# A change to a kernel

A Trainium2 kernel in Tile. Each change is traced through the code before it is run; then its result is given, and at the end why.

## The inputs

From the reference program:

~~~python
D_MODEL = 1024
BATCH = 1
SEQ = 1024
DEPTH = 1
D_SSM = 1024
D_ATTN = 1024
D_MIX = D_SSM + D_ATTN
SSM_HEAD_DIM = 64
SSM_HEADS = D_SSM // SSM_HEAD_DIM
SSM_GROUPS = 2
SSM_HPG = SSM_HEADS // SSM_GROUPS
D_STATE = 128
D_CONV = 5
CHUNK = 128
CONV_CH = D_SSM + 2 * SSM_GROUPS * D_STATE
ATTN_HEAD_DIM = 64
ATTN_HEADS = D_ATTN // ATTN_HEAD_DIM
KV_HEADS = 4
Q_PER_KV = ATTN_HEADS // KV_HEADS
WINDOW = 128
BLK = 128
NUM_BUCKETS = 32
MAX_DISTANCE = 128
MAX_EXACT = 8
EPS = 1e-6
NEG_INF = -1e30
PROJ_SIZES = [
    D_SSM,
    CONV_CH,
    2 * SSM_HEADS,
    ATTN_HEADS * ATTN_HEAD_DIM,
    KV_HEADS * ATTN_HEAD_DIM,
    KV_HEADS * ATTN_HEAD_DIM,
    D_ATTN,
]
D_PROJ = int(sum(PROJ_SIZES))
PROJ_SPLITS = [int(s) for s in np.cumsum(PROJ_SIZES)[:-1]]
kernel_name = "hymba_ssd_swa_bidir_layer"
_drawn_inputs = setup_inputs
def setup_inputs(seed: int = 0) -> dict:
    key = jax.random.key(seed)
    ks = jax.random.split(key, 16)
    f32 = jnp.float32
    x = jax.random.normal(ks[0], (BATCH, SEQ, D_MODEL), f32)
    norm_in_g = 1.0 + 0.02 * jax.random.normal(ks[1], (D_MODEL,), f32)
    w_in = jax.random.normal(ks[2], (D_MODEL, D_PROJ), f32) * D_MODEL ** -0.5
    conv_w = jax.random.normal(ks[3], (D_CONV, CONV_CH), f32) * D_CONV ** -0.5
    conv_b = 0.02 * jax.random.normal(ks[4], (CONV_CH,), f32)
    dt0 = jnp.exp(jax.random.uniform(ks[5], (2, SSM_HEADS), f32,
                                     math.log(1e-3), math.log(1e-1)))
    dt_bias = dt0 + jnp.log(-jnp.expm1(-dt0))
    a_log = jnp.log(jax.random.uniform(ks[6], (2, SSM_HEADS), f32, 1.0, 16.0))
    d_skip = 1.0 + 0.1 * jax.random.normal(ks[7], (SSM_HEADS,), f32)
    ssd_norm_g = 1.0 + 0.02 * jax.random.normal(ks[8], (D_SSM,), f32)
    rel_bias = 0.1 * jax.random.normal(ks[9], (NUM_BUCKETS, ATTN_HEADS), f32)
    sink = 0.5 * jax.random.normal(ks[10], (ATTN_HEADS,), f32)
    attn_norm_g = 1.0 + 0.02 * jax.random.normal(ks[11], (D_ATTN,), f32)
    w_out = jax.random.normal(ks[12], (DEPTH, D_MIX, D_MODEL), f32) * D_MIX ** -0.5
    final_norm_g = 1.0 + 0.02 * jax.random.normal(ks[13], (D_MODEL,), f32)
    return {"x": x, "norm_in_g": norm_in_g, "w_in": w_in, "conv_w": conv_w,
            "conv_b": conv_b, "dt_bias": dt_bias, "a_log": a_log, "d_skip": d_skip,
            "ssd_norm_g": ssd_norm_g, "rel_bias": rel_bias, "sink": sink,
            "attn_norm_g": attn_norm_g, "w_out": w_out, "final_norm_g": final_norm_g}
def setup_inputs(seed=0):
    import zlib
    import numpy as np
    out = dict(_drawn_inputs(seed))
    spreads = {}
    factors = {'conv_b': 3.514,
     'ssd_norm_g': 6.181,
     'sink': 8.0,
     'attn_norm_g': 5.653,
     'final_norm_g': 2.738}
    for name, (base, spread) in spreads.items():
        noise = np.random.default_rng([zlib.crc32(name.encode()), seed]).standard_normal(out[name].shape)
        drawn = base * np.exp(spread * noise) if base else spread * noise
        out[name] = __import__('jax').numpy.asarray(drawn.astype(out[name].dtype))
    for name, factor in factors.items():
        out[name] = (out[name] * factor).astype(out[name].dtype)
    return out
~~~

## The kernel

This version passes the check below.

~~~python
from contextlib import ExitStack
import numpy as np
import concourse.bass as bass
import concourse.tile as tile
from concourse import bass_utils, mybir
from concourse.masks import make_identity
from concourse._compat import with_exitstack
F32 = mybir.dt.float32
F32R = mybir.dt.float32r
AF = mybir.ActivationFunctionType
ALU = mybir.AluOpType
PSUM = bass.MemoryType.PSUM
P = 128
S = 1024
D = 1024
NSB = S // P
NKB = D // P
H2 = S // 2
NG = 2
HPG = 8
NH = 16
NKV = 4
EPS = 1e-6
NEG = -1e30
XBC0, Z0, Q0, K0, GA0 = 0, 12, 20, 28, 30
NBLK = 38
@with_exitstack
def kernel_body(
    ctx: ExitStack,
    tc: tile.TileContext,
    x: bass.AP,
    w_blk: bass.AP,
    w_vdt: bass.AP,
    w_out: bass.AP,
    prm: bass.AP,
    dt_bias: bass.AP,
    a_log: bass.AP,
    d_skip: bass.AP,
    sink: bass.AP,
    rel_bias: bass.AP,
    fin_g: bass.AP,
    c_tri: bass.AP,
    c_hot: bass.AP,
    out: bass.AP,
    dbg=None,
):
    nc = tc.nc
    V, A, G, T = nc.vector, nc.scalar, nc.gpsimd, nc.tensor
    def scratch(name, shape, dt):
        if dbg is not None and name in dbg:
            return dbg[name]
        return tc.dram_tile(shape, dt, name=name)
    cs_d = scratch("cs_d", [2, P, P], F32)
    vec_d = scratch("vec_d", [NH, 512], F32)
    rep_d = scratch("rep_d", [NH, P, 512], F32)
    z_d = scratch("z_d", [8, P, S], F32)
    ga_d = scratch("ga_d", [8, P, S], F32)
    q_d = scratch("q_d", [2, NKV, 64, 16, 4, 64], F32)
    k_d = scratch("k_d", [2, NKV, 64, S], F32)
    v_d = scratch("v_d", [NKV, NSB, P, P], F32)
    yb_d = scratch("yb_d", [NG, NSB, P, 512], F32)
    y_d = scratch("y_d", [2, NSB, P, NG, 512], F32)
    rd_d = scratch("rd_d", [NKV, 2, 16, P], F32)
    o_d = scratch("o_d", [2, NSB, P, 8, P], F32)
    def pool(stack, name, bufs=1, **kw):
        return stack.enter_context(
            tc.tile_pool(name=name, bufs=bufs, reuse_waits="tile", **kw))
    const = pool(ctx, "const", side="left")
    psum = pool(ctx, "psum", space=PSUM)
    def bank(tag):
        return psum.tile([P, 512], F32, tag=tag, name=tag,
                         bufs={"mm": 3, "t": 2, "s": 2, "y": 1}[tag])
    prm_sb = const.tile([P, 96], F32, name="prm_sb")
    nc.sync.dma_start(out=prm_sb, in_=prm)
    g_in = prm_sb[:, 0:8]
    ssd_g = prm_sb[:, 80:88]
    att_g = prm_sb[:, 88:96]
    ident = const.tile([P, P], F32, name="ident")
    make_identity(nc, ident)
    nhalf = const.tile([P, 16], F32, name="nhalf")
    G.memset(nhalf, -0.5)
    ones = const.tile([P, P], F32, name="ones")
    G.memset(ones, 1.0)
    cw = prm_sb[:, 8:80]
    V.tensor_scalar(out=cw, in0=cw, scalar1=0.5, scalar2=None, op0=ALU.mult)
    dt = const.tile([P, 2, NSB, NH], F32, name="dt")
    cst = const.tile([P, 2, NSB, NH], F32, name="cst")
    ecs = const.tile([P, 2, NSB, NH], F32, name="ecs")
    wst = const.tile([P, 2, NSB, NH], F32, name="wst")
    dec = const.tile([P, 2, NSB, NH], F32, name="dec")
    ssq = const.tile([P, NG, NSB], F32, name="ssq")
    snk = const.tile([P, NH // 2], F32, name="snk")
    for a in range(2):
        r = sink[a:a + 1]
        nc.sync.dma_start(out=snk[a * 64:(a + 1) * 64],
                          in_=bass.AP(tensor=r.tensor, offset=r.offset, ap=[[0, 64], [2, NH // 2]]))
    nsnk = const.tile([P, NH // 2], F32, name="nsnk")
    V.tensor_scalar(out=nsnk, in0=snk, scalar1=-1.0, scalar2=None, op0=ALU.mult)
    def rsqrt(dst, src, scale, eps):
        n = src.shape[1]
        V.tensor_scalar(out=dst, in0=src, scalar1=scale, scalar2=eps, op0=ALU.mult, op1=ALU.add)
        G.tensor_tensor(out=dst, in0=dst, in1=nhalf[:, 0:n], op=ALU.pow)
    pa = ctx.enter_context(ExitStack())
    hp = pool(pa, "hp", side="left")
    wp = pool(pa, "wp", bufs=2, side="left")
    hhi = [hp.tile([P, NKB, H2], F32R, name=f"hhi{i}") for i in range(2)]
    hlo = [hp.tile([P, NKB, H2], F32R, name=f"hlo{i}") for i in range(2)]
    nsplit = [0]
    def load_split(src, shape, wpool, tag="w", eng=None):
        raw = wpool.tile(shape, F32, tag=tag + "raw", name=tag + "raw")
        nc.sync.dma_start(out=raw, in_=src)
        hi = wpool.tile(shape, F32R, tag=tag + "hi", name=tag + "hi")
        lo = wpool.tile(shape, F32R, tag=tag + "lo", name=tag + "lo")
        A.activation(out=hi, in_=raw, func=AF.Copy)
        nsplit[0] += 1
        eng = eng or (G if nsplit[0] % 3 == 0 else V)
        eng.tensor_tensor(out=lo, in0=raw, in1=hi.bitcast(F32), op=ALU.subtract)
        return hi, lo
    def proj_half(ws, sh):
        hi, lo = ws
        ps = bank("mm")
        n = 0
        for kb in range(NKB):
            for l, r in ((hi, hhi), (hi, hlo), (lo, hhi)):
                T.matmul(ps, lhsT=l[:, kb, :], rhs=r[sh][:, kb, :],
                         start=(n == 0), stop=(n == 3 * NKB - 1))
                n += 1
        return ps
    def proj_T(blk):
        if blk in early:
            yield from enumerate(early.pop(blk))
        else:
            ws = load_split(w_blk[blk], [P, NKB, P], wp)
            for sh in range(2):
                yield sh, proj_half(ws, sh)
    ev = pool(pa, "ev", bufs=2, side="left")
    cpc = ctx.enter_context(ExitStack())
    cp = pool(cpc, "cp", bufs=2, side="left")
    ssd = ctx.enter_context(ExitStack())
    gp = pool(ssd, "gp", side="right")
    def group_tiles():
        return (gp.tile([P, S], F32, tag="BT", name="BT"), gp.tile([P, S], F32, tag="CT", name="CT"),
                gp.tile([P, NSB, P], F32, tag="Bk", name="Bk"), gp.tile([P, NSB, 512], F32, tag="xk", name="xk"))
    tiles = group_tiles()
    s1c = ExitStack()
    s1 = pool(s1c, "s1", side="right")
    pre, early = {}, {}
    xts = [cp.tile([P, S + 4], F32, tag="pad", name="xt0")[:, 0:D]]
    xts += [tiles[3][:, 2 * i:2 * i + 2, :].rearrange("p b e -> p (b e)") for i in range(4)]
    xts += [tiles[2].rearrange("p b e -> p (b e)"), tiles[1], tiles[0]]
    for sb, xt in enumerate(xts):
        nc.sync.dma_start(out=xt, in_=x[sb * P:(sb + 1) * P, :])
        if sb == 3:
            pre[XBC0 + 8] = load_split(w_blk[XBC0 + 8], [P, NKB, P], wp, eng=G)
        if sb == 5:
            pre[XBC0 + 10] = load_split(w_blk[XBC0 + 10], [P, NKB, P], wp, eng=G)
    whi, wlo = load_split(w_vdt, [P, NKB, 288], s1, tag="wv", eng=G)
    for sh in range(2):
        banks = [bank(t) for t in (("mm", "mm", "mm", "t", "t", "s", "s", "y") if sh == 0 else "tstsytst")]
        for j, xt in enumerate(xts[4 * sh:4 * sh + 4]):
            junk = cp.tile([P, D], F32, tag="acc", name="junk")
            ss = s1.tile([P, 1], F32, tag="ss", name="ss", bufs=8)
            A.activation(out=junk, in_=xt, func=AF.Square, accum_out=ss)
            rs = s1.tile([P, 1], F32, tag="rs", name="rs", bufs=8)
            rsqrt(rs, ss, 1.0 / D, EPS)
            V.tensor_scalar(out=xt, in0=xt, scalar1=rs, scalar2=None, op0=ALU.mult)
            if sh == 0:
                for kb in range(NKB):
                    T.transpose(banks[kb][:, j * P:(j + 1) * P], xt[:, kb * P:(kb + 1) * P], ident)
        for kb in range(NKB):
            ps = banks[kb]
            if sh == 1:
                for j in range(4):
                    T.transpose(ps[:, j * P:(j + 1) * P], xts[4 * sh + j][:, kb * P:(kb + 1) * P], ident)
            A.activation(out=hhi[sh][:, kb, :], in_=ps, func=AF.Copy, scale=g_in[:, kb:kb + 1])
            V.scalar_tensor_tensor(out=hlo[sh][:, kb, :], in0=ps, scalar=g_in[:, kb:kb + 1],
                                   in1=hhi[sh][:, kb, :].bitcast(F32),
                                   op0=ALU.mult, op1=ALU.subtract)
        for blk, ws in pre.items():
            early.setdefault(blk, []).append(proj_half(ws, sh))
    dsb = gp.tile([P, NH], F32, name="dsb")
    nc.sync.dma_start(out=dsb, in_=bass.AP(tensor=d_skip.tensor, offset=d_skip.offset, ap=[[0, P], [1, NH]]))
    msk = gp.tile([P, 2, P], F32, name="msk")
    nc.sync.dma_start(out=msk, in_=c_tri)
    def conv(blk, dst):
        pad = cp.tile([P, S + 4], F32, tag="pad", name="pad")
        G.memset(pad[:, 0:2], 0.0)
        G.memset(pad[:, S + 2:S + 4], 0.0)
        for sh, ps in proj_T(XBC0 + blk):
            A.activation(out=pad[:, 2 + sh * H2:2 + (sh + 1) * H2], in_=ps, func=AF.Copy)
        acc = cp.tile([P, S], F32, tag="acc", name="acc")
        A.activation(out=acc, in_=pad[:, 0:S], func=AF.Identity,
                     scale=cw[:, blk * 6:blk * 6 + 1], bias=cw[:, blk * 6 + 5:blk * 6 + 6])
        for k in range(1, 5):
            V.scalar_tensor_tensor(out=acc, in0=pad[:, k:k + S], scalar=cw[:, blk * 6 + k:blk * 6 + k + 1],
                                   in1=acc, op0=ALU.mult, op1=ALU.add)
        th = pad[:, 0:S]
        A.activation(out=th, in_=acc, func=AF.Tanh)
        V.scalar_tensor_tensor(out=dst, in0=th, scalar=1.0, in1=acc, op0=ALU.add, op1=ALU.mult)
    def to_tokens(src, dst):
        for sh in range(2):
            ps = bank("t")
            for j in range(4):
                c = sh * 4 + j
                T.transpose(ps[:, j * P:(j + 1) * P], src[:, c * P:(c + 1) * P], ident)
            A.activation(out=dst[:, sh * 4:(sh + 1) * 4, :],
                         in_=ps.rearrange("p (c e) -> p c e", c=4), func=AF.Copy)
    def conv_bc(g, BT, CT, Bk):
        conv(8 + g, BT)
        to_tokens(BT, Bk)
        conv(10 + g, CT)
    conv_bc(0, *tiles[:3])
    with s1c:
        dtb = s1.tile([P, 32], F32, name="dtb")
        nc.sync.dma_start(out=dtb, in_=bass.AP(tensor=dt_bias.tensor, offset=dt_bias.offset, ap=[[0, P], [1, 32]]))
        Ab = s1.tile([P, 32], F32, name="Ab")
        nc.sync.dma_start(out=Ab, in_=bass.AP(tensor=a_log.tensor, offset=a_log.offset, ap=[[0, P], [1, 32]]))
        A.activation(out=Ab, in_=Ab, func=AF.Exp)
        tri = s1.tile([P, 2, P], F32, name="tri")
        nc.sync.dma_start(out=tri, in_=c_tri)
        dtr = s1.tile([P, NSB, 32], F32, name="dtr")
        for sb in range(NSB):
            sh, j = divmod(sb, 4)
            ps = bank("mm")
            n = 0
            for kb in range(NKB):
                for l, r in ((hhi, whi), (hlo, whi), (hhi, wlo)):
                    T.matmul(ps[:, 0:288], lhsT=l[sh][:, kb, j * P:(j + 1) * P], rhs=r[:, kb, :],
                             start=(n == 0), stop=(n == 3 * NKB - 1))
                    n += 1
            V.tensor_tensor(out=dtr[:, sb, :], in0=ps[:, 0:32], in1=dtb, op=ALU.add)
            vt = s1.tile([P, NKV, 2, 64], F32R, tag="vt", name="vt", bufs=2)
            pv = ps[:, 32:288].rearrange("p (k d) -> p k d", k=NKV)
            A.activation(out=vt[:, :, 0, :], in_=pv, func=AF.Copy)
            V.tensor_tensor(out=vt[:, :, 1, :], in0=pv, in1=vt[:, :, 0, :].bitcast(F32), op=ALU.subtract)
            nc.sync.dma_start(out=v_d[:, sb].rearrange("k t c -> t k c"),
                              in_=vt.bitcast(F32).rearrange("p k a d -> p k (a d)"))
        u = dtr.rearrange("p c k -> p (c k)")
        t1 = s1.tile([P, 256], F32, name="t1")
        t2 = s1.tile([P, 256], F32, name="t2")
        t3 = s1.tile([P, 256], F32, name="t3")
        V.scalar_tensor_tensor(out=t1, in0=u, scalar=-1.0, in1=u, op0=ALU.mult, op1=ALU.max)
        A.activation(out=t1, in_=t1, func=AF.Exp, scale=-1.0)
        V.tensor_scalar(out=t2, in0=t1, scalar1=2.0, scalar2=None, op0=ALU.add)
        V.reciprocal(out=t2, in_=t2)
        V.tensor_tensor(out=t1, in0=t1, in1=t2, op=ALU.mult)
        V.tensor_tensor(out=t2, in0=t1, in1=t1, op=ALU.mult)
        V.tensor_scalar(out=t3, in0=t2, scalar1=1.0 / 17, scalar2=None, op0=ALU.mult)
        for k in (15, 13, 11, 9, 7, 5, 3):
            V.scalar_tensor_tensor(out=t3, in0=t3, scalar=1.0 / k, in1=t2, op0=ALU.add, op1=ALU.mult)
        V.scalar_tensor_tensor(out=t3, in0=t3, scalar=1.0, in1=t1, op0=ALU.add, op1=ALU.mult)
        V.tensor_scalar(out=t2, in0=u, scalar1=0.0, scalar2=None, op0=ALU.max)
        av = s1.tile([P, 2, NSB, NH], F32, name="av")
        t3v = t3.rearrange("p (c k) -> p c k", k=32)
        t2v = t2.rearrange("p (c k) -> p c k", k=32)
        for d in range(2):
            V.scalar_tensor_tensor(out=dt[:, d], in0=t3v[:, :, d * NH:(d + 1) * NH], scalar=2.0,
                                   in1=t2v[:, :, d * NH:(d + 1) * NH], op0=ALU.mult, op1=ALU.add)
            V.scalar_tensor_tensor(
                out=av[:, d], in0=dt[:, d], scalar=-1.0,
                in1=Ab[:, d * NH:(d + 1) * NH].unsqueeze(1).broadcast_to([P, NSB, NH]),
                op0=ALU.mult, op1=ALU.mult)
        ps = bank("t")
        for d in range(2):
            T.matmul(ps[:, d * P:(d + 1) * P], lhsT=av[:, d].rearrange("p c h -> p (c h)"),
                     rhs=tri[:, d, :], start=True, stop=True)
        csT = s1.tile([P, 2, P], F32, name="csT")
        V.tensor_copy(csT, ps[:, 0:256].rearrange("p (d l) -> p d l", d=2))
        nc.sync.dma_start(out=cs_d.rearrange("d c l -> c d l"), in_=csT)
        ps = bank("t")
        for d in range(2):
            T.transpose(ps[:, d * P:(d + 1) * P], csT[:, d, :], ident)
        cf = cst.rearrange("p d c h -> p (d c h)")
        V.tensor_copy(cf, ps[:, 0:256])
        A.activation(out=ecs.rearrange("p d c h -> p (d c h)"), in_=cf, func=AF.Exp)
        ps = bank("t")
        T.matmul(ps[:, 0:256], lhsT=ones, rhs=av.rearrange("p d c h -> p (d c h)"), start=True, stop=True)
        A.activation(out=dec.rearrange("p d c h -> p (d c h)"), in_=ps[:, 0:256], func=AF.Exp)
        V.tensor_tensor(out=t1, in0=ps[:, 0:256], in1=cf, op=ALU.subtract)
        A.activation(out=t1, in_=t1, func=AF.Exp)
        V.tensor_tensor(out=wst.rearrange("p d c h -> p (d c h)"), in0=t1,
                        in1=dt.rearrange("p d c h -> p (d c h)"), op=ALU.mult)
        rb = s1.tile([64, NH], F32, name="rb")
        G.memset(rb, NEG)
        nc.sync.dma_start(out=rb[0:32], in_=rel_bias)
        hot = s1.tile([33, 512], F32, name="hot")
        nc.sync.dma_start(out=hot, in_=c_hot)
        ps = bank("t")
        T.matmul(ps[0:NH, :], lhsT=rb[0:33, :], rhs=hot, start=True, stop=True)
        vec = s1.tile([NH, 512], F32, name="vec")
        V.tensor_copy(vec, ps[0:NH, :])
        nc.sync.dma_start(out=vec_d, in_=vec)
        for kv in range(NKV):
            r = vec_d[4 * kv:4 * kv + 4, :]
            nc.sync.dma_start(out=rep_d[4 * kv:4 * kv + 4],
                              in_=bass.AP(tensor=r.tensor, offset=r.offset, ap=[[512, 4], [0, P], [1, 512]]))
    def fill_gate(blk, dst):
        for sh, ps in proj_T(blk):
            th = ev.tile([P, H2], F32, tag="hi", name="gth")
            A.activation(out=th, in_=ps, func=AF.Tanh, scale=0.5)
            zt = ev.tile([P, H2], F32, tag="lo", name="gz")
            V.scalar_tensor_tensor(out=zt, in0=th, scalar=1.0, in1=ps, op0=ALU.add, op1=ALU.mult)
            nc.sync.dma_start(out=dst[:, sh * H2:(sh + 1) * H2], in_=zt)
            yield
    def fill_qk(blk, store, scale):
        for sh, ps in proj_T(blk):
            hi = ev.tile([P, H2], F32R, tag="hi", name="qhi")
            lo = ev.tile([P, H2], F32R, tag="lo", name="qlo")
            A.activation(out=hi, in_=ps, func=AF.Copy, scale=scale)
            V.scalar_tensor_tensor(out=lo, in0=ps, scalar=scale, in1=hi.bitcast(F32),
                                   op0=ALU.mult, op1=ALU.subtract)
            for i, t in enumerate((hi.bitcast(F32), lo.bitcast(F32))):
                store(i, sh, t)
            yield
    def store_k(b):
        def store(i, sh, t):
            nc.sync.dma_start(out=k_d[i, 2 * b:2 * b + 2].rearrange("h d s -> (h d) s")[:, sh * H2:(sh + 1) * H2], in_=t)
        return store
    def store_q(b):
        def store(i, sh, t):
            for j in range(2):
                nc.sync.dma_start(out=q_d[i, b // 2, :, 8 * sh:8 * sh + 8, 2 * (b % 2) + j, :],
                                  in_=t[j * 64:(j + 1) * 64, :].rearrange("d (c q) -> d c q", q=64))
        return store
    PRE, RATE0, RATE1 = 12, 1, 1.2
    fillers = [(fill_gate, (Z0 + b, z_d[b])) for b in range(8)]
    for b in range(2):
        fillers.append((fill_qk, (K0 + b, store_k(b), 1.0)))
    for b in range(0, 8, 2):
        fillers += [(fill_qk, (Q0 + c, store_q(c), 0.125)) for c in (b, b + 1)]
        fillers += [(fill_gate, (GA0 + c, ga_d[c])) for c in (b, b + 1)]
    halves_left = (None for f, a in fillers for _ in f(*a))
    RATES = (1, 1, 1, 1)
    credit = [0]
    def fill(rate):
        credit[0] += rate
        while credit[0] >= 1:
            next(halves_left)
            credit[0] -= 1
    sp = pool(ssd, "sp", bufs=2, side="right")
    def hb(t, d, c, g):
        return t[:, d, c, g * HPG:(g + 1) * HPG]
    def bc(t, n):
        return t.unsqueeze(2).broadcast_to([P, HPG, n])
    def v3(t):
        return t.rearrange("p (h d) -> p h d", h=HPG)
    for g in range(NG):
        if g > 0:
            tiles = group_tiles()
            conv_bc(g, *tiles[:3])
        BT, CT, Bk, xk = tiles
        for b in range(4):
            cv = cp.tile([P, S], F32, tag="acc", name="cv")
            conv(4 * g + b, cv)
            to_tokens(cv, xk[:, :, b * P:(b + 1) * P])
        def weighted(c, d):
            xd = sp.tile([P, 512], F32, tag="xd", name="xd")
            G.tensor_tensor(out=v3(xd), in0=v3(xk[:, c, :]), in1=bc(hb(wst, d, c, g), 64), op=ALU.mult)
            return xd
        def advance(Sold, c, d):
            ps = bank("s")
            T.matmul(ps, lhsT=Bk[:, c, :], rhs=weighted(c, d), start=True, stop=True)
            Sn = sp.tile([P, 512], F32, tag=f"S{d}", name=f"S{d}")
            if Sold is None:
                A.activation(out=Sn, in_=ps, func=AF.Copy)
            else:
                G.tensor_tensor(out=v3(Sn), in0=v3(Sold), in1=bc(hb(dec, d, c, g), 64), op=ALU.mult)
                V.tensor_tensor(out=Sn, in0=Sn, in1=ps, op=ALU.add)
            return Sn
        def y_off(Sx, c, d, dst):
            ps = bank("s")
            T.matmul(ps, lhsT=CT[:, c * P:(c + 1) * P], rhs=Sx, start=True, stop=True)
            V.tensor_tensor(out=v3(dst), in0=v3(ps), in1=bc(hb(ecs, d, c, g), 64), op=ALU.mult)
        Sb = None
        for c in range(NSB - 1, -1, -1):
            yb = sp.tile([P, 512], F32, tag="yb", name="yb")
            G.tensor_tensor(out=v3(yb), in0=v3(xk[:, c, :]),
                            in1=bc(dsb[:, g * HPG:(g + 1) * HPG], 64), op=ALU.mult)
            if Sb is not None:
                yo = sp.tile([P, 512], F32, tag="yo", name="yo", bufs=1)
                y_off(Sb, c, 1, yo)
                G.tensor_tensor(out=yb, in0=yb, in1=yo, op=ALU.add)
            nc.sync.dma_start(out=yb_d[g, c], in_=yb)
            if c > 0:
                Sb = advance(Sb, c, 1)
            fill(RATES[2 * g])
        Sf = None
        def scores(c):
            cb = []
            for d in range(2):
                t = sp.tile([P, HPG, P], F32, tag=f"cb{d}", name=f"cb{d}", bufs=1 + d)
                r = cs_d[d, c * NH + g * HPG:c * NH + (g + 1) * HPG, :]
                nc.sync.dma_start(out=t, in_=bass.AP(tensor=r.tensor, offset=r.offset,
                                                     ap=[[0, P], [P, HPG], [1, P]]))
                cb.append(t)
            ps = bank("t")
            T.matmul(ps[:, 0:P], lhsT=BT[:, c * P:(c + 1) * P], rhs=CT[:, c * P:(c + 1) * P],
                     start=True, stop=True)
            CB = sp.tile([P, 2, P], F32, tag="CB", name="CB")
            for d in range(2):
                V.tensor_tensor(out=CB[:, d, :], in0=ps[:, 0:P], in1=msk[:, d, :], op=ALU.mult)
            E = sp.tile([P, HPG, P], F32, tag="E", name="E")
            G.tensor_tensor(out=E, in0=cb[0], in1=bc(hb(cst, 0, c, g), P), op=ALU.subtract)
            M = sp.tile([P, HPG, P], F32, tag="M", name="M")
            G.tensor_tensor(out=M, in0=CB[:, 0, :].unsqueeze(1).broadcast_to([P, HPG, P]),
                            in1=bc(hb(dt, 0, c, g), P), op=ALU.mult)
            for h in range(HPG):
                hh = g * HPG + h
                V.scalar_tensor_tensor(out=E[:, h, :], in0=cb[1][:, h, :], scalar=cst[:, 1, c, hh:hh + 1],
                                       in1=E[:, h, :], op0=ALU.subtract, op1=ALU.min)
                V.scalar_tensor_tensor(out=M[:, h, :], in0=CB[:, 1, :], scalar=dt[:, 1, c, hh:hh + 1],
                                       in1=M[:, h, :], op0=ALU.mult, op1=ALU.add)
            A.activation(out=E, in_=E, func=AF.Exp)
            V.tensor_tensor(out=M, in0=M, in1=E, op=ALU.mult)
            return M
        sqs = sp.tile([P, NSB, P], F32, tag="sqs", name="sqs", bufs=1)
        Mn = scores(0)
        for c in range(NSB):
            M = Mn
            if c < NSB - 1:
                Mn = scores(c + 1)
            yb = sp.tile([P, 512], F32, tag="yb", name="yb")
            nc.sync.dma_start(out=yb, in_=yb_d[g, c])
            if Sf is not None:
                yo = sp.tile([P, 512], F32, tag="yo", name="yo", bufs=1)
                y_off(Sf, c, 0, yo)
                G.tensor_tensor(out=yb, in0=yb, in1=yo, op=ALU.add)
            py = bank("y")
            for h in range(HPG):
                T.matmul(py[:, h * 64:(h + 1) * 64], lhsT=M[:, h, :],
                         rhs=xk[:, c, h * 64:(h + 1) * 64], start=True, stop=True)
            V.tensor_tensor(out=yb, in0=py, in1=yb, op=ALU.add)
            if c < NSB - 1:
                Sf = advance(Sf, c, 0)
            zt = sp.tile([P, 4, P], F32, tag="zt", name="zt", bufs=1)
            nc.sync.dma_start(out=zt, in_=z_d[g * 4:(g + 1) * 4, :, c * P:(c + 1) * P].rearrange("b p s -> p b s"))
            ps = bank("t")
            for b in range(4):
                T.transpose(ps[:, b * P:(b + 1) * P], yb[:, b * P:(b + 1) * P], ident)
            yg = sp.tile([P, 512], F32, tag="yg", name="yg", bufs=1)
            V.tensor_tensor(out=yg, in0=ps, in1=zt.rearrange("p b s -> p (b s)"), op=ALU.mult)
            yh = sp.tile([P, 512], F32R, tag="yh", name="yh", bufs=1)
            yl = sp.tile([P, 512], F32R, tag="yl", name="yl", bufs=1)
            A.activation(out=yh, in_=yg, func=AF.Copy)
            V.tensor_tensor(out=yl, in0=yg, in1=yh.bitcast(F32), op=ALU.subtract)
            nc.sync.dma_start(out=y_d[0, c, :, g, :], in_=yh.bitcast(F32))
            nc.sync.dma_start(out=y_d[1, c, :, g, :], in_=yl.bitcast(F32))
            A.activation(out=yg, in_=yg, func=AF.Square)
            G.tensor_tensor(out=yg[:, 0:256], in0=yg[:, 0:256], in1=yg[:, 256:512], op=ALU.add)
            G.tensor_tensor(out=sqs[:, c, :], in0=yg[:, 0:P], in1=yg[:, P:256], op=ALU.add)
            fill(RATES[2 * g + 1])
        ps = bank("t")
        for c in range(NSB):
            T.matmul(ps[:, c:c + 1], lhsT=sqs[:, c, :], rhs=ones[:, 0:1], start=True, stop=True)
        V.tensor_copy(ssq[:, g, :], ps[:, 0:NSB])
    ssd.close()
    rs_s = const.tile([P, NG, NSB], F32, name="rs_s")
    rsqrt(rs_s.rearrange("p g c -> p (g c)"), ssq.rearrange("p g c -> p (g c)"), 1.0 / 512, 4 * EPS)
    def load_raw(rp, kb):
        raw = rp.tile([P, D], F32, tag="oraw", name="oraw", bufs=2)
        nc.sync.dma_start(out=raw, in_=w_out[kb * P:(kb + 1) * P, :])
        return raw
    def split_wout(wo, raw, gain, eng=V):
        hi = wo.tile([P, D], F32R, tag="ohi", name="ohi", bufs=6)
        lo = wo.tile([P, D], F32R, tag="olo", name="olo", bufs=6)
        A.activation(out=hi, in_=raw, func=AF.Copy, scale=gain)
        eng.scalar_tensor_tensor(out=lo, in0=raw, scalar=gain, in1=hi.bitcast(F32),
                               op0=ALU.mult, op1=ALU.subtract)
        return hi, lo
    def load_y(yp, src, n):
        r = []
        for hl in range(2):
            t = yp.tile([P, n * P], F32R, tag=f"y{hl}", name=f"y{hl}")
            nc.sync.dma_start(out=t.bitcast(F32), in_=src[hl])
            r.append(t)
        return r
    def oproj(ps, y, ws, dh):
        n = 0
        last = 3 * len(ws) - 1
        for kb, (hi, lo) in enumerate(ws):
            for l, r in ((y[0], hi), (y[1], hi), (y[0], lo)):
                T.matmul(ps, lhsT=l[:, kb * P:(kb + 1) * P], rhs=r[:, dh * 512:(dh + 1) * 512],
                         start=(n == 0), stop=(n == last))
                n += 1
    accs = []
    SWITCH = 9
    ONPOOL = ()
    SPLIT1 = (6, 9, 11, 13)
    def out_units(wo):
        raws = [load_raw(wo, kb) for kb in range(2)]
        def weight(kb):
            raw = raws.pop(0)
            w = split_wout(wo, raw, ssd_g[:, kb:kb + 1], G if kb in ONPOOL else V)
            if kb + 2 < 8:
                raws.append(load_raw(wo, kb + 2))
            return w
        def load(g, sb):
            return load_y(wo, [y_d[hl, sb, :, g, :] for hl in range(2)], 4)
        ws = [[weight(kb) for kb in range(4)], []]
        todo = [(g, sb) for g in range(NG) for sb in range(NSB)]
        nxt = load(*todo[0])
        yield
        n = 0
        for i, (g, sb) in enumerate(todo):
            y, nxt = nxt, load(*todo[i + 1]) if i + 1 < len(todo) else None
            if g == 0:
                accs.append(wo.tile([P, D], F32, tag="acc", name="acc", bufs=NSB))
                nc.sync.dma_start(out=accs[sb], in_=x[sb * P:(sb + 1) * P, :])
            while g == 1 and len(ws[1]) < 4:
                ws[1].append(weight(4 + len(ws[1])))
            for dh in range(2):
                ps = bank("mm")
                oproj(ps, y, ws[g], dh)
                a = accs[sb][:, dh * 512:(dh + 1) * 512]
                V.scalar_tensor_tensor(out=a, in0=ps, scalar=rs_s[:, g, sb:sb + 1], in1=a,
                                       op0=ALU.mult, op1=ALU.add)
                if n in SPLIT1:
                    ws[1].append(weight(4 + len(ws[1])))
                n += 1
                yield
    cpc.close()
    fill(PRE)
    atc = ctx.enter_context(ExitStack())
    sqp = pool(ctx, "sqp", side="right")
    sqa = sqp.tile([P, NSB, P], F32, name="sqa")
    at = pool(atc, "at", bufs=2, side="right")
    def load_kv(kv):
        khh = at.tile([P, S], F32R, tag="khh", name="khh")
        kll = at.tile([P, S], F32R, tag="kll", name="kll")
        for t, hl in ((khh, 0), (kll, 1)):
            for half in range(2):
                nc.sync.dma_start(out=t[half * 64:(half + 1) * 64, :].bitcast(F32), in_=k_d[hl, kv])
        vt = at.tile([P, NSB, P], F32R, tag="vt", name="vt")
        nc.sync.dma_start(out=vt.bitcast(F32), in_=v_d[kv].rearrange("b t c -> t b c"))
        bias = at.tile([P, 2, 448], F32, tag="bias", name="bias")
        for h in range(4):
            r = rep_d[kv * 4 + h, 0:1, 63:511]
            nc.sync.dma_start(out=bias[(h % 2) * 64:(h % 2 + 1) * 64, h // 2, :],
                              in_=bass.AP(tensor=r.tensor, offset=r.offset, ap=[[511, 64], [1, 448]]))
        return khh, kll, vt, bias
    kvs = {}
    lgs = [at.tile([P, 2, 2, 384], F32, name=f"lg{i}", bufs=1) for i in range(2)]
    for t in lgs:
        G.memset(t[:, :, 0, 320:384], 0.0)
        G.memset(t[:, :, 1, 0:64], 0.0)
    def window(qb):
        T0, T1 = max(qb - 1, 0), min(qb + 2, NSB)
        return T0, T1 - T0, (T0 - (qb - 1)) * P
    halves = {}
    def half_tiles(kv, hf):
        sm = sqp.tile([P, 16], F32, tag="sm", name="sm", bufs=2)
        og = sqp.tile([P, 2, H2], F32, tag="og", name="og", bufs=2)
        return sm, og
    def softmax(kv, qb):
        if kv not in kvs:
            kvs[kv] = load_kv(kv)
        khh, kll, vt, bias = kvs[kv]
        qt = at.tile([P, 2, 4, 64], F32R, tag="qt", name="qt", bufs=3)
        for hl in range(2):
            nc.sync.dma_start(out=qt[hl * 64:(hl + 1) * 64].bitcast(F32), in_=q_d[hl, kv, :, 2 * qb:2 * qb + 2])
        lg = lgs[(kv * NSB + qb) % 2]
        nm = at.tile([P, 4], F32, tag="nm", name="nm", bufs=3)
        if qb % 4 == 0:
            halves[kv, qb // 4] = half_tiles(kv, qb // 4)
        smh = halves[kv, qb // 4][0].rearrange("p (b c s) -> p b c s", b=2, c=4)
        sm = smh[:, :, qb % 4, :]
        for hp in range(2):
            sk = slice(2 * kv + hp, 2 * kv + hp + 1)
            for sub in range(2):
                k = 2 * hp + sub
                c0, c1 = ((128, 384) if qb == 0 else (0, 256) if qb == NSB - 1 else
                          (64 * sub, 64 * sub + 320))
                N, b0, k0 = c1 - c0, 64 + c0 - 64 * sub, (qb - 1) * P + c0
                ps = bank("s")
                for i, kt in enumerate((khh, kll)):
                    T.matmul(ps[:, 0:N], lhsT=qt[:, sub, 2 * hp:2 * hp + 2, :],
                             rhs=kt[:, k0:k0 + N], start=(i == 0), stop=(i == 1))
                l = lg[:, hp, sub, c0:c1]
                V.tensor_tensor_reduce(out=l, in0=ps[:, 0:N], in1=bias[:, hp, b0:b0 + N],
                                       scale=-1.0, scalar=nsnk[:, sk], op0=ALU.add, op1=ALU.min,
                                       accum_out=nm[:, k:k + 1])
                A.activation(out=l, in_=l, func=AF.Exp, scale=-1.0,
                             bias=nm[:, k:k + 1], accum_out=sm[:, hp, sub:sub + 1])
        n2 = nm.rearrange("p (b s) -> p b s", b=2)
        V.tensor_tensor(out=n2, in0=n2, in1=snk[:, 2 * kv:2 * kv + 2].unsqueeze(2).broadcast_to([P, 2, 2]),
                        op=ALU.add)
        A.activation(out=nm, in_=nm, func=AF.Exp)
        V.tensor_tensor(out=sm, in0=sm, in1=n2, op=ALU.add)
        V.reciprocal(out=sm, in_=sm)
        return lg
    def weigh(kv, qb, lg):
        vt = kvs[kv][2]
        T0, nt, bo = window(qb)
        po = bank("y")
        def pv(i, ph, pl):
            for j, r in enumerate((ph, pl)):
                ins = T.matmul(po, lhsT=vt[:, T0 + i, :], rhs=r,
                               start=(i == 0 and j == 0), stop=(i == nt - 1 and j == 1))
            return ins
        prev = None
        for i in range(nt):
            ps = bank("t")
            for k in range(4):
                T.transpose(ps[:, k * P:(k + 1) * P], lg[:, k // 2, k % 2, bo + i * P:bo + (i + 1) * P], ident)
            ph = at.tile([P, 512], F32R, tag="ph", name="ph", bufs=3)
            pl = at.tile([P, 512], F32R, tag="pl", name="pl", bufs=3)
            A.activation(out=ph, in_=ps, func=AF.Copy)
            V.tensor_tensor(out=pl, in0=ps, in1=ph.bitcast(F32), op=ALU.subtract)
            if prev is not None:
                pv(*prev)
            prev = (i, ph, pl)
        last = pv(*prev)
        pov = po.rearrange("p (b s a q) -> p b s a q", b=2, s=2, a=2)
        c = qb % 4
        og = halves[kv, qb // 4][1][:, :, c * P:(c + 1) * P].rearrange("p b (s q) -> p b s q", s=2)
        A.activation(out=og[0:64], in_=pov[64:128, :, :, 0, :], func=AF.Copy)
        A.activation(out=og[64:128], in_=pov[0:64, :, :, 1, :], func=AF.Copy)
        V.tensor_tensor(out=og[0:64], in0=pov[0:64, :, :, 0, :], in1=og[0:64], op=ALU.add)
        V.tensor_tensor(out=og[64:128], in0=pov[64:128, :, :, 1, :], in1=og[64:128], op=ALU.add)
        return last
    def gate(kv, hf):
        sm, og = halves[kv, hf]
        gt = sqp.tile([P, 2, H2], F32, tag="gt", name="gt")
        nc.sync.dma_start(out=gt, in_=ga_d[2 * kv:2 * kv + 2, :, hf * H2:(hf + 1) * H2].rearrange("b p s -> p b s"))
        ps = bank("t")
        T.transpose(ps[0:16, 0:P], sm, ident)
        rdt = sqp.tile([16, P], F32, tag="rdt", name="rdt")
        A.activation(out=rdt, in_=ps[0:16, 0:P], func=AF.Copy)
        nc.sync.dma_start(out=rd_d[kv, hf], in_=rdt)
        rdb = sqp.tile([P, 2, H2], F32, tag="rdb", name="rdb")
        for a in range(2):
            r = rd_d[kv, hf, 0:1, a * 64:a * 64 + 64]
            nc.sync.dma_start(out=rdb[a * 64:(a + 1) * 64].rearrange("p j (c q) -> p (j c) q", c=8),
                              in_=bass.AP(tensor=r.tensor, offset=r.offset, ap=[[0, 64], [P, 16], [1, 64]]))
        G.tensor_tensor(out=gt, in0=gt, in1=rdb, op=ALU.mult)
        G.tensor_tensor(out=og, in0=og, in1=gt, op=ALU.mult)
        G.tensor_tensor(out=gt, in0=og, in1=og, op=ALU.mult)
        sq = sqa[:, 4 * hf:4 * hf + 4, :].rearrange("p c s -> p (c s)")
        if kv == 0:
            G.tensor_tensor(out=sq, in0=gt[:, 0, :], in1=gt[:, 1, :], op=ALU.add)
        else:
            G.tensor_tensor(out=sq, in0=sq, in1=gt[:, 0, :], op=ALU.add)
            G.tensor_tensor(out=sq, in0=sq, in1=gt[:, 1, :], op=ALU.add)
        oh = sqp.tile([P, 2, H2], F32R, tag="oh", name="oh")
        G.tensor_copy(oh, og)
        G.tensor_tensor(out=og, in0=og, in1=oh.bitcast(F32), op=ALU.subtract)
        return kv, hf, oh, og
    def store_o(kv, hf, oh, og):
        for hl, t in enumerate((oh.bitcast(F32), og)):
            for j in range(2):
                nc.sync.dma_start(out=o_d[hl, 4 * hf:4 * hf + 4, :, 2 * kv + j, :].rearrange("c p s -> p c s"),
                                  in_=t[:, j, :].rearrange("p (c s) -> p c s", c=4))
    steps = [(kv, qb) for kv in range(NKV) for qb in range(NSB)]
    lg = softmax(*steps[0])
    units = halves_left
    per, credit, last = RATE0, 0, None
    for n, st in enumerate(steps):
        cur = lg
        if n + 1 < len(steps):
            lg = softmax(*steps[n + 1])
        before = last
        last = weigh(*st, cur)
        if st[1] % 4 == 3:
            res = gate(st[0], st[1] // 4)
            if n < len(steps) - 1:
                store_o(*res)
        if n == SWITCH:
            for _ in halves_left:
                pass
            pa.close()
            wo = pool(ctx, "wo", bufs=2, side="left")
            units, per, credit = out_units(wo), RATE1, 0
        with ExitStack() as order:
            if before is not None:
                order.enter_context(tc.issue_after(before.ins))
            credit += per
            while credit >= 1:
                next(units, None)
                credit -= 1
    for _ in units:
        pass
    rs_a = const.tile([P, NSB], F32, name="rs_a")
    def rs_half(hf):
        ps = bank("t")
        for j in range(4):
            T.matmul(ps[:, j:j + 1], lhsT=sqa[:, 4 * hf + j, :], rhs=ones[:, 0:1], start=True, stop=True)
        rsqrt(rs_a[:, 4 * hf:4 * hf + 4], ps[:, 0:4], 1.0 / D, 4 * EPS)
    wsa = [split_wout(wo, load_raw(wo, 8 + kb), att_g[:, kb:kb + 1]) for kb in range(2)]
    rs_half(0)
    atc.close()
    fp = pool(ctx, "fp", bufs=2, side="right")
    wsa += [split_wout(fp, load_raw(fp, 8 + kb), att_g[:, kb:kb + 1]) for kb in range(2, 8)]
    fg = fp.tile([P, D], F32, name="fg", bufs=1)
    nc.sync.dma_start(out=fg, in_=bass.AP(tensor=fin_g.tensor, offset=fin_g.offset, ap=[[0, P], [1, D]]))
    for sb in range(NSB):
        if sb == 1:
            store_o(*res)
        if sb == 4:
            rs_half(1)
        y = load_y(fp, [o_d[hl, sb].rearrange("p b s -> p (b s)") for hl in range(2)], 8)
        fin = accs[sb]
        if sb < NSB - 1:
            cuts = [(0, 0, 512), (1, 0, 512)]
        else:
            cuts = [(0, 0, 512), (1, 0, 256), (1, 256, 512)]
        ss = fp.tile([P, 3], F32, tag="fss", name="fss")
        for i, (dh, c0, c1) in enumerate(cuts):
            if c0 == 0:
                ps = bank("mm")
                oproj(ps, y, wsa, dh)
            a = fin[:, dh * 512 + c0:dh * 512 + c1]
            V.scalar_tensor_tensor(out=a, in0=ps[:, c0:c1], scalar=rs_a[:, sb:sb + 1], in1=a,
                                   op0=ALU.mult, op1=ALU.add)
            sq = fp.tile([P, 512], F32, tag="fsq", name="fsq")
            A.activation(out=sq[:, 0:c1 - c0], in_=a, func=AF.Square, accum_out=ss[:, i:i + 1])
        rs = fp.tile([P, 1], F32, tag="frs", name="frs")
        V.tensor_tensor(out=rs, in0=ss[:, 0:1], in1=ss[:, 1:2], op=ALU.add)
        if sb < NSB - 1:
            rsqrt(rs, rs, 1.0 / D, EPS)
            V.scalar_tensor_tensor(out=fin, in0=fin, scalar=rs, in1=fg, op0=ALU.mult, op1=ALU.mult)
            nc.sync.dma_start(out=out[sb * P:(sb + 1) * P, :], in_=fin)
        else:
            V.tensor_tensor(out=rs, in0=rs, in1=ss[:, 2:3], op=ALU.add)
            rsqrt(rs, rs, 1.0 / D, EPS)
            for eng, c0, c1 in ((G, 0, 512), (V, 512, 768), (V, 768, D)):
                eng.tensor_tensor(out=fin[:, c0:c1], in0=fin[:, c0:c1], in1=fg[:, c0:c1], op=ALU.mult)
            V.tensor_scalar(out=fin[:, 512:D], in0=fin[:, 512:D], scalar1=rs, scalar2=None, op0=ALU.mult)
            nc.sync.dma_start(out=out[sb * P:(sb + 1) * P, 512:D], in_=fin[:, 512:D])
            A.activation(out=fin[:, 0:512], in_=fin[:, 0:512], func=AF.Copy, scale=rs)
            nc.scalar.dma_start(out=out[sb * P:(sb + 1) * P, 0:512], in_=fin[:, 0:512])
def _constants():
    tri = np.zeros((P, 2, P), np.float32)
    j = np.arange(P)
    tri[:, 0, :] = j[:, None] <= j[None, :]
    tri[:, 1, :] = j[:, None] >= j[None, :]
    steps = np.array([1, 2, 3, 4, 5, 6, 7, 8, 12, 16, 23, 32, 46, 64, 91])
    hot = np.zeros((33, 512), np.float32)
    for i in range(511):
        rel = i - 255
        n = abs(rel)
        row = 32 if n > 128 else int((steps <= n).sum()) + (16 if rel > 0 else 0)
        hot[row, i] = 1.0
    return tri, hot
def _layout(inputs):
    w = np.asarray(inputs["w_in"])
    cols = lambda a, n: w[:, a:a + n]
    blk = np.concatenate([cols(1024, 1536), cols(0, 1024), cols(2592, 1024), cols(3616, 256), cols(4128, 1024)], 1)
    blk = np.ascontiguousarray(blk.reshape(NKB, P, NBLK, P).transpose(2, 1, 0, 3))
    vdt = np.concatenate([cols(2560, 32), cols(3872, 256)], 1)
    vdt = np.ascontiguousarray(vdt.reshape(NKB, P, 288).transpose(1, 0, 2))
    pk = lambda n: np.asarray(inputs[n]).reshape(-1, P).T
    cwb = np.concatenate([np.asarray(inputs["conv_w"]), np.asarray(inputs["conv_b"])[None]], 0)
    cwb = cwb.reshape(6, 12, P).transpose(2, 1, 0).reshape(P, 72)
    prm = np.ascontiguousarray(np.concatenate([pk("norm_in_g"), cwb, pk("ssd_norm_g"), pk("attn_norm_g")], 1))
    tri, hot = _constants()
    c = lambda n: np.ascontiguousarray(np.asarray(inputs[n]))
    return {
        "x": c("x").reshape(S, D), "w_blk": blk, "w_vdt": vdt, "w_out": c("w_out").reshape(2 * D, D),
        "prm": prm, "dt_bias": c("dt_bias"), "a_log": c("a_log"), "d_skip": c("d_skip"), "sink": c("sink"),
        "rel_bias": c("rel_bias"), "fin_g": c("final_norm_g"), "c_tri": tri, "c_hot": hot,
    }
def kernel(**inputs):
    import concourse.bacc as _bacc
    import concourse.tile as _tile
    from concourse import mybir as _mybir
    from concourse.bass_utils import run_bass_kernel_spmd as _run
    nc = _bacc.Bacc("TRN2", target_bir_lowering=False, num_devices=1)
    arrays, args = {}, []
    for name, a in _layout(inputs).items():
        arrays[f"in_{name}_dram"] = a
        args.append(nc.dram_tensor(f"in_{name}_dram", a.shape, _mybir.dt.from_np(a.dtype), kind="ExternalInput").ap())
    args.append(nc.dram_tensor("out_0_dram", (S, D), _mybir.dt.float32, kind="ExternalOutput").ap())
    with _tile.TileContext(nc, schedule_with_timeline_sim=True) as tc:
        kernel_body(tc, *args)
    r = _run(nc, [arrays], core_ids=[0])
    return r.results[0]["out_0_dram"].reshape(1, S, D)
~~~

## The check

Each version is built for the chip and then run in the instruction-level simulator with its race detector on. The run must end, and the outputs must be finite and agree with the reference within bounds. A version can fail by a data race, a semaphore race, a deadlock, NaN or inf, wrong values, a read of memory that it has not written, or a refusal by the build. The simulator fills memory that was never written with NaN and refuses most reads of bytes that still belong to an earlier tile. Tile gives a tile its slot at its first write; tiles of one tag take their slots in the order in which the code first writes them, while other ready work may be reordered; a deadlock over slots is found when the kernel is built.

## Change 1, to the kernel above

~~~diff
--- before.py
+++ after.py
@@ -532,20 +532,14 @@
                 nc.sync.dma_start(out=t[half * 64:(half + 1) * 64, :].bitcast(F32), in_=k_d[hl, kv])
         vt = at.tile([P, NSB, P], F32R, tag="vt", name="vt")
         nc.sync.dma_start(out=vt.bitcast(F32), in_=v_d[kv].rearrange("b t c -> t b c"))
-        bias = at.tile([P, 2, 448], F32, tag="bias", name="bias")
+        bias = at.tile([P, 2, 320], F32, tag="bias", name="bias")
         for h in range(4):
-            r = rep_d[kv * 4 + h, 0:1, 63:511]
+            r = rep_d[kv * 4 + h, 0:1, 127:447]
             nc.sync.dma_start(out=bias[(h % 2) * 64:(h % 2 + 1) * 64, h // 2, :],
-                              in_=bass.AP(tensor=r.tensor, offset=r.offset, ap=[[511, 64], [1, 448]]))
+                              in_=bass.AP(tensor=r.tensor, offset=r.offset, ap=[[511, 64], [1, 320]]))
         return khh, kll, vt, bias
     kvs = {}
-    lgs = [at.tile([P, 2, 2, 384], F32, name=f"lg{i}", bufs=1) for i in range(2)]
-    for t in lgs:
-        G.memset(t[:, :, 0, 320:384], 0.0)
-        G.memset(t[:, :, 1, 0:64], 0.0)
-    def window(qb):
-        T0, T1 = max(qb - 1, 0), min(qb + 2, NSB)
-        return T0, T1 - T0, (T0 - (qb - 1)) * P
+    lgs = [at.tile([P, 2, 640], F32, name=f"lg{i}", bufs=1) for i in range(2)]
     halves = {}
     def half_tiles(kv, hf):
         sm = sqp.tile([P, 16], F32, tag="sm", name="sm", bufs=2)
@@ -568,15 +562,16 @@
             sk = slice(2 * kv + hp, 2 * kv + hp + 1)
             for sub in range(2):
                 k = 2 * hp + sub
-                c0, c1 = ((128, 384) if qb == 0 else (0, 256) if qb == NSB - 1 else
-                          (64 * sub, 64 * sub + 320))
-                N, b0, k0 = c1 - c0, 64 + c0 - 64 * sub, (qb - 1) * P + c0
+                f0, f1 = 64 * sub, 64 * sub + 320
+                c0, c1 = (128, 384) if qb == 0 else (0, 256) if qb == NSB - 1 else (f0, f1)
+                d0, d1 = max(f0, c0), min(f1, c1)
+                k0 = (qb - 1) * P + c0
                 ps = bank("s")
                 for i, kt in enumerate((khh, kll)):
-                    T.matmul(ps[:, 0:N], lhsT=qt[:, sub, 2 * hp:2 * hp + 2, :],
-                             rhs=kt[:, k0:k0 + N], start=(i == 0), stop=(i == 1))
-                l = lg[:, hp, sub, c0:c1]
-                V.tensor_tensor_reduce(out=l, in0=ps[:, 0:N], in1=bias[:, hp, b0:b0 + N],
+                    T.matmul(ps[:, 0:c1 - c0], lhsT=qt[:, sub, 2 * hp:2 * hp + 2, :],
+                             rhs=kt[:, k0:k0 + c1 - c0], start=(i == 0), stop=(i == 1))
+                l = lg[:, hp, 320 * sub + d0 - f0:320 * sub + d1 - f0]
+                V.tensor_tensor_reduce(out=l, in0=ps[:, d0 - c0:d1 - c0], in1=bias[:, hp, d0 - f0:d1 - f0],
                                        scale=-1.0, scalar=nsnk[:, sk], op0=ALU.add, op1=ALU.min,
                                        accum_out=nm[:, k:k + 1])
                 A.activation(out=l, in_=l, func=AF.Exp, scale=-1.0,
@@ -590,27 +585,38 @@
         return lg
     def weigh(kv, qb, lg):
         vt = kvs[kv][2]
-        T0, nt, bo = window(qb)
         po = bank("y")
-        def pv(i, ph, pl):
-            for j, r in enumerate((ph, pl)):
-                ins = T.matmul(po, lhsT=vt[:, T0 + i, :], rhs=r,
-                               start=(i == 0 and j == 0), stop=(i == nt - 1 and j == 1))
+        lo, hi = qb > 0, qb < NSB - 1
+        groups = [[(0, 128, ((0, qb - 1, 0, P),))] * lo + [(128, 256, ((0, qb, 0, P),))],
+                  [(384, 512, ((1, qb, 0, P),))] + [(512, 640, ((1, qb + 1, 0, P),))] * hi,
+                  [(256, 384 if lo else 320, ((0, qb + 1, 0, 64),) * hi + ((1, qb - 1, 64, P),) * lo)]]
+        left = [2 * sum(len(p[2]) for g in groups for p in g)]
+        total = left[0]
+        def pv(group, ph, pl):
+            for n, (_, _, prods) in enumerate(group):
+                for sub, t, p0, p1 in prods:
+                    for r in (ph, pl):
+                        left[0] -= 1
+                        ins = T.matmul(po[:, sub * 256:(sub + 1) * 256], lhsT=vt[p0:p1, t, :],
+                                       rhs=r[p0:p1, n * 256:(n + 1) * 256],
+                                       start=left[0] == total - 1, stop=left[0] == 0)
             return ins
         prev = None
-        for i in range(nt):
+        for group in groups:
             ps = bank("t")
-            for k in range(4):
-                T.transpose(ps[:, k * P:(k + 1) * P], lg[:, k // 2, k % 2, bo + i * P:bo + (i + 1) * P], ident)
+            n, w = 256 * len(group), max(c1 - c0 for c0, c1, _ in group)
+            for i, (c0, c1, _) in enumerate(group):
+                for hp in range(2):
+                    T.transpose(ps[0:c1 - c0, i * 256 + hp * P:i * 256 + (hp + 1) * P], lg[:, hp, c0:c1], ident)
             ph = at.tile([P, 512], F32R, tag="ph", name="ph", bufs=3)
             pl = at.tile([P, 512], F32R, tag="pl", name="pl", bufs=3)
-            A.activation(out=ph, in_=ps, func=AF.Copy)
-            V.tensor_tensor(out=pl, in0=ps, in1=ph.bitcast(F32), op=ALU.subtract)
+            A.activation(out=ph[0:w, 0:n], in_=ps[0:w, 0:n], func=AF.Copy)
+            V.tensor_tensor(out=pl[0:w, 0:n], in0=ps[0:w, 0:n], in1=ph[0:w, 0:n].bitcast(F32), op=ALU.subtract)
             if prev is not None:
                 pv(*prev)
-            prev = (i, ph, pl)
+            prev = (group, ph, pl)
         last = pv(*prev)
-        pov = po.rearrange("p (b s a q) -> p b s a q", b=2, s=2, a=2)
+        pov = po.rearrange("p (s b a q) -> p b s a q", s=2, b=2, a=2)
         c = qb % 4
         og = halves[kv, qb // 4][1][:, :, c * P:(c + 1) * P].rearrange("p b (s q) -> p b s q", s=2)
         A.activation(out=og[0:64], in_=pov[64:128, :, :, 0, :], func=AF.Copy)
~~~

### Trace

1. The diff, hunk by hunk.
- `load_kv`: `bias` shrinks to `[P, 2, 320]`, read from `rep_d[..., 127:447]`.
- `lgs`: shape `[P, 2, 640]`, 5120 B per partition instead of 6144; the GpSimd memsets and `window` go.
- `softmax`: new `f0, f1, d0, d1`; slices of bank "s", `lg` and `bias` change.
- `weigh`: three `groups`; partial transposes into bank "t"; partial `ph`/`pl`; matmuls into halves of `po` (bank "y"), some on 64 partitions; `pov` reordered.

2. Bias. The old column was `63 + b0 + j` with `b0 = 64 + c0 - 64*sub`, so key column c maps to `127 + c - 64*sub`. The new one is `127 + (d0 - f0) + j`, the same. With step 511, partition p and column j read `vec` index `127 - p + j`, from 64 to 446, and `rel = j - 128 - p`. Key minus query is `((qb-1)*128 + 64*sub + j) - (qb*128 + 64*sub + p)`, which agrees. The last flat offset is 127 + 63·511 + 319 = 32639, inside the head's 128·512 block.

3. Softmax slices. The `lg` column is `320*sub + c - f0`.
- qb=0: c = 128..384, k0 = 0. Sub 0: d = 128..320, `lg` 128:320, `ps` 0:192, `bias` 128:320. Sub 1: d = 128..384, `lg` 384:640, `ps` 0:256, `bias` 64:320.
- qb=3: `lg` 0:320 and 320:640, keys 256:576 and 320:640.
- qb=7: c = 0..256, k0 = 768. Sub 0: `lg` 0:256. Sub 1: d = 64..256, `lg` 320:512, `ps` 64:256, `bias` 0:192.
The dropped columns have |rel| > 128 and contributed exp(-1e30) = 0, so the sums hold.

4. What the transposes read, with the memsets gone.
- qb=0: groups are (128,256); (384,512), (512,640); (256,320). All were written in step 3.
- qb=3: 0:128, 128:256, 384:512, 512:640, 256:384, all written.
- qb=7 (`lo` true, `hi` false): 0:128, 128:256; 384:512; and (256,384). Does this step write 256:320? Sub 0 stops at 256 and sub 1 starts at 320, so no. The tile is `lgs[(kv*8+7) % 2]` = `lgs[1]`, the same tile object that qb=1, 3 and 5 filled over 0:640. The bytes are finite and belong to this tile. They land in partitions 0:64 of `ph`/`pl`, and the only product is `(1, qb-1, 64, P)`, which reads partitions 64:128. The stale values are never multiplied.
- `lgs[0]` is first used at qb=0, where unwritten 0:128 and 320:384 are excluded by `* lo` and `384 if lo else 320`.
The memsets' removal drops only their edges to the first `lg` readers.

5. Key blocks. Sub 0 columns 0:128, 128:256, 256:320 are block qb-1, block qb and tokens 0:64 of qb+1. Sub 1 column 320+m is key column 64+m: 320:384 is tokens 64:128 of qb-1, 384:512 is block qb, 512:640 is block qb+1. After transposing 256:384, partitions 0:64 pair with `vt[0:64, qb+1]` and 64:128 with `vt[64:128, qb-1]`. The tuples match.

6. Extents. At qb=0 group 3 has w = 64, n = 256; the transposes write `ps[0:64, 0:256]` and the copy reads exactly that. Two-part groups write 128 × 512. The transpose of `lg[:, hp, 256:320]` is 128 × 64 into 64 partitions from partition 0, with the full `ident`. Matmuls read only `r[p0:p1, n*256:(n+1)*256]`, inside the written region. `po` columns are ordered sub, hp, (a q), as `"p (s b a q)"` states.

7. Accumulation flags. For a middle qb, total = 2·(2+2+2) = 12; `left` drops to 11 on the first matmul, so only it has `start`. For qb=0 and qb=7 the total is 8. The first matmul into `po[:, 256:512]` has no `start`. Does it add onto the previous step's result? The Trainium skill, PSUM — Partial Sum Buffer, states that a first matmul clears the written-bits over the whole bank on the quadrants it writes, and that a later group on disjoint columns then overwrites. The first matmul has `lhsT=vt[0:128, t, :]`, 128 output partitions, all four quadrants. Group 2's first matmul overwrites columns 256:512, and later ones add. The transposes in between target bank "t". The values are right.

8. Group 3 at a middle qb. `prods` is `((0, qb+1, 0, 64), (1, qb-1, 64, P))`, so `pv` issues, back to back:
- `po[:, 0:256]` from `vt[0:64]`, `ph[0:64]`, then `pl[0:64]`;
- `po[:, 256:512]` from `vt[64:128]`, `ph[64:128]`, then `pl[64:128]`.
The Trainium skill, TensorE: Matmul & The Clock Gate, states that the row position comes from the operands' start partition, and that matmuls in distinct row groups run concurrently, starting a few ns apart. These are rows 0:64 and rows 64:128, two row tiles of one tiling mode. Both write bank "y" (`bufs=1`, one `po`) on all four quadrants.

9. Is the pair ordered? The PSUM page of step 7 warns that different row tiles may not access one bank at the same time, that software must synchronise them, and that such writes raise the collision error at four or more fp32 columns; here there are 256. Disjoint columns do not help, since the rule is by bank and quadrant. Tile gives two TensorE instructions queue order only, which is not enough across row tiles. Does a semaphore wait fall between them? The third matmul needs `ph` and `vt`, already awaited by the first; the fourth needs `pl`, awaited by the second. No wait depends on the second matmul completing. The conflict stands for qb = 1..6, first at kv=0, qb=1. At qb=0 and qb=7 group 3 has only one row tile. The original used K=128 throughout, so this hazard is new.

10. Legality of the new operands. `lhsT` and `rhs` share start partition 0 or 64, a legal tile position, and the output starts at partition 0. Both are float32r produced as before. Whether float32r is accepted on a 64-row tile at partition 64, the Trainium skill does not say; the builder's check on that, and any build-time check of row tiles sharing a bank, is not printed. The subtract has one PSUM input and one SBUF input, both from partition 0.

11. Space and slots. `bias` and `lgs` shrink. Each step takes three "t" banks and three `ph`/`pl` pairs (`bufs=3`), as a middle step did before. `pv(*prev)` releases a pair before a fourth is needed, so no slot cycle forms.

12. Weighing. Indices, written regions and accumulation flags close in steps 2 to 7. The one fault the printed lines show is step 9: unsynchronised TensorE writes from row tiles 0 and 64 into bank "y", present in the instruction stream on every schedule from (0, 1) onward. A refusal at build time for the same pattern, or a detector that does not flag it, remains possible but rests on unprinted code. The forecast is a PSUM bank conflict reported as a data race.

Verdict before the run: it fails with a data race (chance of passing: 42 in 100).

### Result

The version failed with a data race.

~~~text
PsumBankConflict: PSUM bank conflict (core 0): PE WRITE(y_4637) and the earlier PE WRITE(y_4637) both use PSUM bank 7, partitions 0-31, and nothing orders them: the earlier instruction is PE instruction #2351 and engine PE is only synchronized with PE instructions through #2342. PSUM collision: two Tensor Engine matmuls from different row tiles (stationary operands at SBUF partitions 0 and 64, tiling mode 64x128) write the same PSUM bank quadrant (partitions 0-127 and 0-127) without ordering. The PE array runs different row tiles of one tiling mode concurrently; on trn2 this is NRT error 1004 (PSUM_COLLISION) at 4 or more fp32 columns per matmul and silently wrong sums at 1-2 columns.
Prior Instruction I-4672 :  PE Matmult wait:S[DVE_49]>=636 out=[dt.float32@y_4637_set:[[512, 128], [1, 256]]] in=[dt.float32r@pl_4664_set:[[512, 64], [1, 256]], dt.float32r@vt_4469_set+256:[[1024, 64], [1, 128]]] start_tensor_calc=False stop_tensor_calc=False tile_size=(64, 128) tile_position=(0, 0) 
Current Instruction I-4673 :  PE Matmult out=[dt.float32@y_4637_set+256:[[512, 128], [1, 256]]] in=[dt.float32r@ph_4663_set+32768:[[512, 64], [1, 256]], dt.float32r@vt_4469_set+65536:[[1024, 64], [1, 128]]] start_tensor_calc=False stop_tensor_calc=False tile_size=(64, 128) tile_position=(64, 0) 
~~~

## Trying a fix

Steps 8 and 9 found it: I-4672 and I-4673 are group 3's row-0 and row-64 products in bank 7, with PE synchronized only through #2342, before #2351. A repair must put a completed wait between them; splitting the pair around other groups keeps the layout.

~~~diff
--- before.py
+++ after.py
@@ -588,8 +588,9 @@
         po = bank("y")
         lo, hi = qb > 0, qb < NSB - 1
-        groups = [[(0, 128, ((0, qb - 1, 0, P),))] * lo + [(128, 256, ((0, qb, 0, P),))],
-                  [(384, 512, ((1, qb, 0, P),))] + [(512, 640, ((1, qb + 1, 0, P),))] * hi,
-                  [(256, 384 if lo else 320, ((0, qb + 1, 0, 64),) * hi + ((1, qb - 1, 64, P),) * lo)]]
-        left = [2 * sum(len(p[2]) for g in groups for p in g)]
+        mix = ((0, qb + 1, 0, 64),) * hi + ((1, qb - 1, 64, P),) * lo
+        groups = [[(256, 384 if lo else 320, mix[:1])],
+                  [(0, 128, ((0, qb - 1, 0, P),))] * lo + [(128, 256, ((0, qb, 0, P),))],
+                  [(384, 512, ((1, qb, 0, P),))] + [(512, 640, ((1, qb + 1, 0, P),))] * hi]
+        left = [2 * (sum(len(p[2]) for g in groups for p in g) + len(mix) - 1)]
         total = left[0]
         def pv(group, ph, pl):
@@ -602,11 +603,14 @@
                                        start=left[0] == total - 1, stop=left[0] == 0)
             return ins
-        prev = None
+        prev = late = done = None
         for group in groups:
             ps = bank("t")
             n, w = 256 * len(group), max(c1 - c0 for c0, c1, _ in group)
-            for i, (c0, c1, _) in enumerate(group):
-                for hp in range(2):
-                    T.transpose(ps[0:c1 - c0, i * 256 + hp * P:i * 256 + (hp + 1) * P], lg[:, hp, c0:c1], ident)
+            with ExitStack() as order:
+                if done is not None:
+                    order.enter_context(tc.issue_after(done.ins))
+                for i, (c0, c1, _) in enumerate(group):
+                    for hp in range(2):
+                        T.transpose(ps[0:c1 - c0, i * 256 + hp * P:i * 256 + (hp + 1) * P], lg[:, hp, c0:c1], ident)
             ph = at.tile([P, 512], F32R, tag="ph", name="ph", bufs=3)
             pl = at.tile([P, 512], F32R, tag="pl", name="pl", bufs=3)
@@ -614,7 +618,11 @@
             V.tensor_tensor(out=pl[0:w, 0:n], in0=ps[0:w, 0:n], in1=ph[0:w, 0:n].bitcast(F32), op=ALU.subtract)
             if prev is not None:
-                pv(*prev)
+                done = pv(*prev)
             prev = (group, ph, pl)
+            if late is None:
+                late = ([(256, 384, mix[1:])], ph, pl)
         last = pv(*prev)
+        if mix[1:]:
+            last = pv(*late)
         pov = po.rearrange("p (s b a q) -> p b s a q", s=2, b=2, a=2)
         c = qb % 4
~~~

The last group's transposes now follow the row-0 products on PE; its products wait for copies of those transposes, and the row-64 products come after. That wait covers the row-0 writes. Totals stay 12 and 8 with one start. The mixed pair now lives through the whole step, yet a step uses three `ph`/`pl` pairs against three slots, so no cycle is expected. Risks are the changed tiling-mode sequence in one bank and a later fault the conflict hid. Chance of passing: 77 in 100.

The patched version passed the check.

The pass confirms that the split with its wait removes the conflict and that the values hold; the patched version was not run on a chip. The patch cures the fault. In middle steps it no longer issues the two half products back to back, and it keeps their `ph`/`pl` pair longer. A wait is not the only repair, as "must" above says: a PSUM bank for each row tile would also keep the two apart, though the tags of `bank` already take all eight banks. `issue_after` also binds qb = 0 and 7, where one row tile needs no such order; at qb = 7 the first products are row-64, not "row-0".

## Why change 1 failed

The deciding rule is the one that step 9 cites: row tiles of one tiling mode must not write one bank × quadrant unsynchronised, even in disjoint columns. At 256 columns a chip raises error 1004, so it is harmed too. Before the change `lhsT=vt[:, T0 + i, :]` spanned 128 rows, a single row tile, so queue order was enough.

The trace in hindsight. Steps 8 and 9 decided it, with the right cause.

One statement in step 9 is false as worded: "The original used K=128 throughout". That holds for `pv`, but `lhsT=rb[0:33, :]` has K = 33, alone in its bank.

Step 4's "drops only their edges to the first `lg` readers" is false too, without harm. At qb = 0 the old `l = lg[:, hp, sub, c0:c1]` for sub 0 wrote 128:384, over the memset columns 320:384 of `lgs[0]`, so an edge to that writer went as well.

Step 10 left two points open. Both are settled: the build accepted float32r at `tile_position=(64, 0)` and did not refuse the pair. Step 12's doubt about the detector is settled too. Step 7's "The values are right" was not run for the failing version; the patched version issues the same products in another order, and its values passed. No second fault showed.

To carry over. When a change slices matmul operands to 64 partitions or fewer, list the start partition of each matmul and the bank and quadrants it writes. Two row tiles of one tiling mode writing one bank × quadrant collide even on disjoint columns, unless a wait that covers the earlier matmul's completion, or an explicit drain, lies between them.
